# A change to a kernel

A Trainium2 kernel in Tile for eight cores. Each change is traced through the code before it is run; then its result is given, and at the end why.

## The inputs

From the reference program:

~~~python
D_MODEL = 1024
BATCH = 1
SEQ = 1024
DEPTH = 1
CTX_LEN = 256
GRID_W = 64
HEAD_DIM = 64
GQA_HEADS = 8
GQA_KV_HEADS = 2
GQA_GROUP = GQA_HEADS // GQA_KV_HEADS
DIFF_HEADS = 4
DIFF_V_DIM = 2 * HEAD_DIM
MIX_WIDTH = GQA_HEADS * HEAD_DIM + DIFF_HEADS * DIFF_V_DIM
A_Q_COLS = GQA_HEADS * HEAD_DIM
A_KV_COLS = GQA_KV_HEADS * HEAD_DIM
B_QK_COLS = DIFF_HEADS * 2 * HEAD_DIM
B_V_COLS = DIFF_HEADS * DIFF_V_DIM
QKV_COLS = A_Q_COLS + 2 * A_KV_COLS + 2 * B_QK_COLS + B_V_COLS
Q_BLOCK = 128
ROPE_THETA = 10000.0
N_EXPERTS = 32
TOP_K = 4
D_FF = D_MODEL
SWIGLU_ALPHA = 1.702
SWIGLU_LIMIT = 7.0
EXPERT_BLOCK = 128
N_MOD = 6
EPS = 1e-6
kernel_name = 'hybrid_gqa_diffattn_moe_dit_layer'
_drawn_inputs = setup_float32
def setup_float32(seed: int = 0) -> dict:
    key = jax.random.key(0)
    ks = jax.random.split(key, 21)
    f32 = jnp.float32
    nrm = lambda k, shape, s: jax.random.normal(k, shape, f32) * s
    return {
        'x': nrm(ks[0], (BATCH, SEQ, D_MODEL), 1.0),
        'c': nrm(ks[1], (BATCH, D_MODEL), 1.0),
        'ctx': nrm(ks[2], (BATCH, CTX_LEN, D_MODEL), 1.0),
        'c_ctx': nrm(ks[3], (D_MODEL,), 1.0),
        'w_ada': nrm(ks[4], (DEPTH, D_MODEL, N_MOD * D_MODEL), 0.5 * D_MODEL ** -0.5),
        'b_ada': nrm(ks[5], (DEPTH, N_MOD * D_MODEL), 0.02),
        'g_attn': 1.0 + nrm(ks[6], (DEPTH, D_MODEL), 0.05),
        'w_qkv': nrm(ks[7], (DEPTH, D_MODEL, QKV_COLS), D_MODEL ** -0.5),
        'gqa_q_norm': 1.0 + nrm(ks[8], (DEPTH, HEAD_DIM), 0.05),
        'gqa_k_norm': 1.0 + nrm(ks[9], (DEPTH, HEAD_DIM), 0.05),
        'diff_lambda': nrm(ks[10], (DEPTH, 4, HEAD_DIM), 0.1),
        'diff_subln': 1.0 + nrm(ks[11], (DEPTH, DIFF_V_DIM), 0.05),
        'w_o': nrm(ks[12], (DEPTH, MIX_WIDTH, D_MODEL), MIX_WIDTH ** -0.5),
        'g_ffn': 1.0 + nrm(ks[13], (DEPTH, D_MODEL), 0.05),
        'w_router': nrm(ks[14], (DEPTH, D_MODEL, N_EXPERTS), D_MODEL ** -0.5),
        'b_router': nrm(ks[15], (DEPTH, N_EXPERTS), 0.01),
        'w_in': nrm(ks[16], (DEPTH, N_EXPERTS, D_MODEL, 2 * D_FF), D_MODEL ** -0.5),
        'b_in': nrm(ks[17], (DEPTH, N_EXPERTS, 2 * D_FF), 0.02),
        'w_out': nrm(ks[18], (DEPTH, N_EXPERTS, D_FF, D_MODEL), D_FF ** -0.5),
        'b_out': nrm(ks[19], (DEPTH, N_EXPERTS, D_MODEL), 0.02),
        'g_final': 1.0 + nrm(ks[20], (D_MODEL,), 0.05),
    }
def setup_float32(seed=0):
    import zlib
    import numpy as np
    out = dict(_drawn_inputs(seed))
    spreads = {}
    factors = {'g_attn': 5.981,
     'gqa_q_norm': 8.0,
     'gqa_k_norm': 8.0,
     'diff_lambda': 3.655,
     'diff_subln': 3.831,
     'b_router': 21.079,
     'b_in': 23.407,
     'b_out': 29.661,
     'g_ffn': 3.292}
    for name, (base, spread) in spreads.items():
        noise = np.random.default_rng([zlib.crc32(name.encode()), seed]).standard_normal(out[name].shape)
        drawn = base * np.exp(spread * noise) if base else spread * noise
        out[name] = __import__('jax').numpy.asarray(drawn.astype(out[name].dtype))
    for name, factor in factors.items():
        out[name] = (out[name] * factor).astype(out[name].dtype)
    return out
def setup_inputs():
    return {k: jnp.asarray(v).astype(jnp.bfloat16) for k, v in setup_float32(0).items()}
~~~

## The kernel

This version passes the check below. Parts that the changes do not touch are left out, as marked.

~~~python
import math
import numpy as np
import concourse.bass as bass
from concourse import mybir
from concourse.engine_type import EngineType
F32 = mybir.dt.float32
BF = mybir.dt.bfloat16
FR = mybir.dt.float32r
F16 = mybir.dt.float16
U32 = mybir.dt.uint32
I32 = mybir.dt.int32
ALU = mybir.AluOpType
AF = mybir.ActivationFunctionType
AX = mybir.AxisListType
GROUPS = [list(range(8))]
EPS = 1e-6
TL = 64
CAP = 128 + TL
def input_shard_spec():
    ex = ("core_a", "core_b", "hbm")
    return {
        "w_in": (None, ex, None, None),
        "b_in": (None, ex, None),
        "w_out": (None, ex, None, None),
        "b_out": (None, ex, None),
    }
def _tables():
    rows = 1024 // 64
    row = np.repeat(np.arange(rows, dtype=np.float32), 64)
    col = np.tile(np.arange(64, dtype=np.float32), rows)
    inv = 10000.0 ** (-np.arange(16, dtype=np.float32) / 16)
    ang = np.stack([row[:, None] * inv, col[:, None] * inv], axis=1).astype(np.float32)
    cos, sin = np.cos(ang), np.sin(ang)
    c = np.stack([cos, cos], axis=2).reshape(1024, 64)
    s = np.stack([-sin, sin], axis=2).reshape(1024, 64)
    f = lambda a: a.reshape(8, 128, 64).transpose(1, 0, 2).reshape(128, 512)
    return np.concatenate([f(c), f(s)], axis=1).astype(np.float32)
def _consts():
    p = np.arange(128, dtype=np.float32)[:, None]
    j = np.tile(np.arange(8, dtype=np.float32)[None, :], (128, 1))
    one = np.ones_like(p)
    h, t = p // 64, p % 64
    return np.concatenate(
        [
            np.eye(128, dtype=np.float32),
            np.tile(np.arange(1, CAP + 1, dtype=np.float32)[None, :], (128, 1)),
# ... lines 47 to 57 left out
        ],
        axis=1,
    ).astype(np.float32)
def kernel(tc, ins, outs):
    nc = tc.nc
    V, A, P, T, S = nc.vector, nc.scalar, nc.gpsimd, nc.tensor, nc.sync
# ... lines 64 to 70 left out
    NCST = 128 + CAP + 128 + 17 + 6 + 6
    modrow_d = nc.dram_tensor("modrow", [32, 128], F32)
    h2_d = nc.dram_tensor("h2all", [1024, 1024], BF)
    y_d = nc.dram_tensor("ypart", [1280, 1024], BF)
    with tc.sbuf_pool(name="arena", bufs=1) as ar, tc.sbuf_pool(name="sm", bufs=1) as sm, tc.sbuf_pool(
        name="wk", bufs=2
    ) as wk:
        def at(name, shape, dt, off):
            return ar.tile(shape, dt, name=name, tag=name, offset=off)
        x_sb = at("x_sb", [128, 10, 1024], BF, 0)
        xT = at("xT", [128, 8, 1280], FR, 20480)
        wx = at("wx", [128, 8, 448], FR, 61440)
# ... lines 83 to 85 left out
        TC = at("TC", [128, 8, 2, 64], F32, 113152)
        TS = at("TS", [128, 8, 2, 64], F32, 117248)
        wa1 = at("wa1", [128, 8, 256], BF, 127488)
        wa2 = at("wa2", [128, 8, 512], BF, 131584)
        qk = at("qk", [128, 10, 4, 64], FR, 143872)
        qT = [at(f"qT{c}", [128, 1024], FR, 154272 + 4096 * c) for c in range(2)]
        kT = [at(f"kT{c}", [128, 1280], FR, 162464 + 5120 * c) for c in range(2)]
        vec = sm.tile([18, 128], BF, name="vec")
        vec2 = sm.tile([76, 128], BF, name="vec2")
        gq = sm.tile([128, 2, 64], BF, name="gq")
        idf = sm.tile([128, 128], F32, name="idf")
        xo = sm.tile([128, 1024], BF, name="xo")
        tabs = at("tabs", [128, 2, 8, 64], F32, 139776)
        cst = sm.tile([128, NCST - 128], F32, name="cst")
        dl = sm.tile([128, 4, 64], BF, name="dl")
        subg = sm.tile([128, 128], BF, name="subg")
        brt = sm.tile([128, 32], BF, name="brt")
        wrt = sm.tile([128, 8, 32], BF, name="wrt")
        idb = sm.tile([128, 128], BF, name="idb")
        idr = sm.tile([128, 128], FR, name="idr")
        idh = sm.tile([128, 128], F16, name="idh")
        trih = sm.tile([128, 128], F16, name="trih")
        onesh = sm.tile([128, 128], F16, name="onesh")
        half = sm.tile([128, 32], F32, name="half")
        zt = at("zt", [128, 1024], BF, 121344)
        warm = sm.tile([128, 1], F32, name="warm")
# ... lines 112 to 116 left out
        vcol = sm.tile([128, 76], F32, name="vcol")
        vc = sm.tile([128, 18], F32, name="vc")
        va = sm.tile([128, 10, 65], F16, name="va")
        vb = sm.tile([128, 10, 129], F16, name="vb")
        lam = sm.tile([128, 1], F32, name="lam")
        ss = sm.tile([128, 10], F32, name="ss")
        rs = sm.tile([128, 10], F32, name="rs")
        mods = sm.tile([128, 8, 5], F32, name="mods")
        m2r = sm.tile([4, 128], F32, name="m2r")
        av = sm.tile([128, 2, 8], F32, name="av")
        shh = sm.tile([128, 2, 8], F16, name="shh")
        bx = at("bx", [128, 448], F32, 123392)
        bc = at("bc", [128, 384], F32, 125184)
        s2 = sm.tile([128, 10, 2], F32, name="s2")
        r2 = sm.tile([128, 10, 2], F32, name="r2")
        mxp = sm.tile([128, 2, 8, 2], F32, name="mxp")
        mxb = sm.tile([128, 16 + 128], BF, name="mxb")
        m1x = sm.tile([128, 5], F32, name="m1x")
        def rsqrt(dst, src, n, scale):
            tmp = wk.tile([128, n], F32, name="rsq", tag=f"rsq{n}")
            V.tensor_scalar(tmp[:], src, scale, EPS, op0=ALU.mult, op1=ALU.add)
            return P.tensor_tensor(dst, tmp[:], half[:, 0:n], ALU.pow)
        pid = S.partition_id()
        kv = pid // 4
        dh = pid // 2
        wo = at("wo", [128, 8, 1024], BF, 20480)
        rowb = at("rowb", [128, 4, 1024], F32, 36864)
        boutb = at("boutb", [128, 4, 1024], BF, 53248)
        x1 = at("x1", [128, 1024], F32, 61440)
        gff = at("gff", [128, 1024], BF, 65536)
        gfi = at("gfi", [128, 1024], BF, 67584)
        chunks = {}
        def wsrc(e, kind, h):
            if kind < 2:
                return w_in[e, :, kind * 1024 + h * 512 : kind * 1024 + h * 512 + 512].rearrange("(k p) c -> p k c", p=128)
            return w_out[e, h * 512 : h * 512 + 512, :].rearrange("(k p) c -> p k c", p=128)
        def wshape(kind):
            return [128, 8, 512] if kind < 2 else [128, 4, 1024]
        wlist = [(e, kind, h) for e in range(4) for kind, h in ((0, 0), (1, 0), (0, 1), (1, 1), (2, 0), (2, 1))]
        def load_weights(i0, i1):
            for i in range(i0, i1):
                e, kind, h = wlist[i]
                chunks[wlist[i]] = at(f"wc{i}", wshape(kind), BF, 69632 + 8192 * (i % 10))
                S.dma_start(out=chunks[wlist[i]][:], in_=wsrc(e, kind, h))
        def pool_late(*fs):
            with tc.issue_after(last_pool[0].ins):
                for f in fs:
                    f()
        last_pool = [None]
        ORDER = {EngineType.PE, EngineType.Activation, EngineType.DVE, EngineType.SP}
        with tc.manual_schedule(engines=ORDER):
# ... lines 168 to 174 left out
            S.dma_start(out=xo[:], in_=x_in[bass.ds(pid * 128, 128), :])
            A.dma_start(out=x_sb[:, 0:2, :], in_=ctx_in.rearrange("(t p) d -> p t d", p=128))
            wqv = w_qkv.rearrange("(k p) c -> p k c", p=128)
            def wq_load(lo, w, src):
                return S.dma_start(out=wq[:, :, lo : lo + w], in_=wqv[:, :, bass.ds(src, w)])
# ... lines 180 to 182 left out
            wq_load(256, 64, kv * 64 + 640)
            wq_load(320, 128, dh * 128 + 1792)
            V.memset(warm[:], 0.0)
            V.memset(s2[:], 1.0)
            A.activation(warm[:], warm[:], AF.Exp)
            P.memset(half[:], -0.5)
            P.memset(onesh[:], 1.0)
            P.memset(zt[:], 0.0)
            for c in range(2):
                V.memset(qT[c][64:128, :].bitcast(F32), 0.0)
                P.memset(kT[c][64:128, :].bitcast(F32), 1.0)
            V.tensor_copy(idb[:], idf[:])
            V.tensor_copy(idr[:], idf[:])
            psa = tc.psum_pool(name="psa", bufs=1, reuse_waits="tile")
            pp = psa.__enter__()
            banks = dict(tp=(0, 1), mm=(2, 7), qkv=(3, 4), tq=(5, 6), sp=(0, 2), st=(4, 5, 6), s3=(4, 5, 6, 0, 1), th=(7,), pe=(2, 3, 0, 1), fl=(5,), a=(7,), b=(0, 1), h=(2, 3), c=(4,))
            turn = {}
            def pt_(name, shape, dt, tag):
                k = turn[tag] = turn.get(tag, -1) + 1
                bk = banks[tag]
                return pp.tile(shape, dt, name=f"{name}_{tag}{k}", tag=f"{name}_{tag}{k}", offset=2048 * bk[k % len(bk)])
            vps = pt_("vps", [128, 18], BF, "tp")
            T.transpose(vps[:], vec[:], idb[0:18, 0:18])
            V.tensor_copy(vc[:], vps[:])
            e1 = sm.tile([128, 16], F32, name="e1")
            A.activation(e1[:], vc[:, 0:16], AF.Exp, scale=-1.0)
            V.tensor_scalar(e1[:], e1[:], 1.0, None, op0=ALU.add)
            V.reciprocal(e1[:], e1[:])
            sf = sm.tile([128, 2, 8], F32, name="sf")
            V.tensor_tensor(sf[:].rearrange("p v k -> p (v k)"), vc[:, 0:16], e1[:], ALU.mult)
            sc4 = sm.tile([128, 8, 4], BF, name="sc4")
# ... lines 214 to 216 left out
            )
            mp = pt_("mp", [128, 2, 4], F32, "mm")
            for i in range(2):
                for k in range(8):
                    T.matmul(mp[:, i, :], wa1[:, k, i * 128 : i * 128 + 128], sc4[:, k, :], start=k == 0, stop=k == 7)
            m1s = sm.tile([128, 2, 4], F32, name="m1s")
# ... lines 223 to 232 left out
            tc.add_manual_dep(
# ... lines 234 to 239 left out
            for i in range(4):
                S.dma_start(
                    out=x_sb[:, 2 + 2 * i : 4 + 2 * i, :],
                    in_=x_in[256 * i : 256 * i + 256, :].rearrange("(t p) d -> p t d", p=128),
                )
# ... lines 245 to 253 left out
            S.dma_start(out=brt[:], in_=ins["b_router"][0].partition_broadcast(128))
            S.dma_start(out=wrt[:], in_=ins["w_router"][0].rearrange("(k p) c -> p k c", p=128))
            S.dma_start(
                out=y_d[:, :].rearrange("(a p) d -> p a d", p=128), in_=zt[:].unsqueeze(1).to_broadcast([128, 10, 1024])
            )
            P.memset(va[:, :, 64:65], 1.0)
            P.memset(vb[:, :, 128:129], 1.0)
            P.memset(mxb[:], 0.0)
            P.tensor_copy(idh[:], idf[:])
            def xpose(t):
                tp = pt_("tp", [128, 8, 128], BF, "tp")
                for k in range(8):
                    T.transpose(tp[:, k, :], x_sb[:, t, k * 128 : k * 128 + 128], idb[:])
                (V.tensor_copy if t in (1, 4, 8) else A.copy)(xT[:, :, t * 128 : t * 128 + 128], tp[:])
            for t in range(2):
                xpose(t)
            for t in range(2):
                A.activation(scr[:], x_sb[:, t, :], AF.Square, accum_out=ss[:, t : t + 1])
            gps = pt_("gps", [128, 8], BF, "tp")
            T.transpose(gps[:], vec2[0:8, :], idb[0:8, 0:8])
            V.tensor_copy(vcol[:, 0:8], gps[:])
            md = sm.tile([128, 16, 2], F32, name="md")
# ... lines 276 to 281 left out
            def bias(v, bt, c0):
                bp = pt_("bp", [128, 448], F32, "mm")
                for k in range(8):
                    T.matmul(
                        bp[:, 0 : 448 - c0],
                        shh[:, v, k : k + 1].to_broadcast([128, 128]),
                        wq[:, k, c0:448],
                        start=k == 0,
                        stop=k == 7,
                    )
                V.tensor_copy(bt[:], bp[:, 0 : 448 - c0]) if v else A.copy(bt[:], bp[:, 0 : 448 - c0])
            bias(1, bc, 64)
            for k in range(8):
                if k % 3 != 2:
                    A.mul(wcx[:, k, :], wq[:, k, 64:448], av[:, 1, k : k + 1])
                else:
                    V.tensor_scalar(wcx[:, k, :], wq[:, k, 64:448], av[:, 1, k : k + 1], None, op0=ALU.mult)
            bias(0, bx, 0)
            for k in range(8):
                if k < 2:
                    wxi = P.tensor_scalar(wx[:, k, :], wq[:, k, :], av[:, 0, k : k + 1], None, op0=ALU.mult)
                elif k < 5:
                    V.tensor_scalar(wx[:, k, :], wq[:, k, :], av[:, 0, k : k + 1], None, op0=ALU.mult)
                else:
                    A.mul(wx[:, k, :], wq[:, k, :], av[:, 0, k : k + 1])
            with tc.issue_after(wxi.ins):
# ... lines 308 to 321 left out
            ev = [0]
            def heads_t(t0, t1, chs, tag="tq"):
                n = t1 - t0
                for ch in chs:
                    tq = pt_("tq", [128, 512], F32, tag)
                    for j in range(n):
                        T.matmul(tq[0:64, j * 128 : j * 128 + 128], qk[:, t0 + j, ch, :], idr[:], start=True, stop=True)
                    off = (t0 if ch % 2 else t0 - 2) * 128
                    dst = (kT if ch % 2 else qT)[ch // 2]
                    A.copy(dst[0:64, off : off + n * 128], tq[0:64, 0 : n * 128])
            def rope(t0, half_, tab_c, tab_s, mid=None):
                c0 = 128 * half_
                t1_ = at(f"ropa{t0}{half_}", [128, 4, 128], F32, 12288 if half_ else (0, 12288)[t0 // 6])
                t2_ = at(f"ropb{t0}{half_}", [128, 4, 128], F32, 14336 if half_ else (2048, 14336)[t0 // 6])
                rr = rows[:, t0 : t0 + 4, c0 : c0 + 128]
                last_pool[0] = P.tensor_tensor(
# ... lines 338 to 342 left out
                if half_:
# ... lines 344 to 346 left out
                    for h in range(2):
                        for c in range(2):
                            V.tensor_tensor(o5[:, :, c, :, h, :], r5[:, :, c, :, 1 - h, :], s5[:, :, :, h, :], ALU.mult)
                else:
                    r5 = rr.rearrange("p t (b h f) -> p t b h f", h=2, f=16)
                    o5 = t2_[:].rearrange("p t (b h f) -> p t b h f", h=2, f=16)
# ... lines 353 to 363 left out
            jk = sm.tile([128, 64], F32, name="jk")
            def project(t):
                c0 = 64 if t < 2 else 0
                w = wcx if t < 2 else wx
                ps = pt_("ps", [128, 448], F32, "qkv")
                for k in range(8):
                    T.matmul(ps[:, 0 : 448 - c0], xT[:, k, t * 128 : t * 128 + 128], w[:, k, :], start=k == 0, stop=k == 7)
                V.scalar_tensor_tensor(
                    rows[:, t, c0:448],
                    ps[:, 0 : 448 - c0],
                    rs[:, t : t + 1],
                    (bc if t < 2 else bx)[:],
                    op0=ALU.mult,
                    op1=ALU.add,
                )
                for c in range(1 if t < 2 else 0, 2):
                    A.activation(jk[:], rv[:, t, c, :], AF.Square, accum_out=s2[:, t, c : c + 1])
            def norms(t0, t1):
                rsqrt(
                    r2[:, t0:t1].rearrange("p a b -> p (a b)"),
                    s2[:, t0:t1].rearrange("p a b -> p (a b)"),
                    2 * (t1 - t0),
                    1.0 / 64,
                )
            def rope_b(t0):
                u = t0 - 2
                rope(t0, 1, tabs[:, 0, u : u + 4].unsqueeze(2).to_broadcast([128, 4, 2, 64]), tabs[:, 1, u : u + 4])
            def rope_a(t0, mid=None):
                u = t0 - 2
                nv = rv[:, t0 : t0 + 4, 0:2, :]
                V.tensor_tensor(nv, nv, r2[:, t0 : t0 + 4].unsqueeze(3).to_broadcast([128, 4, 2, 64]), ALU.mult)
                rope(t0, 0, TC[:, u : u + 4], TS[:, u : u + 4], mid)
            def values(t0, t1):
                P.tensor_copy(va[:, t0:t1, 0:64], rv[:, t0:t1, 4, :])
                A.copy(vb[:, t0:t1, 0:128], rows[:, t0:t1, 320:448])
# ... lines 399 to 416 left out
            project(4)
            vps2f = pt_("vps2f", [128, 68], F32, "mm")
            T.matmul(vps2f[:], vec2[:], idb[0:76, 8:76], start=True, stop=True)
            V.tensor_copy(vcol[:, 8:76], vps2f[:])
            mp2 = pt_("mp2", [128, 4, 2], F32, "mm")
            for i in range(4):
                for k in range(8):
                    T.matmul(mp2[:, i, :], wa2[:, k, i * 128 : i * 128 + 128], sc4[:, k, 0:4:2], start=k == 0, stop=k == 7)
            m2s = sm.tile([128, 4, 2], F32, name="m2s")
            V.tensor_copy(m2s[:], mp2[:])
            m2 = sm.tile([128, 4], F32, name="m2")
# ... lines 428 to 432 left out
            norms(2, 6)
            m2p = pt_("m2p", [4, 128], F32, "mm")
            T.transpose(m2p[:], m2[:], idf[:])
            V.tensor_copy(m2r[:], m2p[:])
# ... lines 437 to 441 left out
            xpose(9)
            project(6)
            values(2, 6)
            project(7)
            heads_t(2, 6, (3, 2))
            rope_a(2)
            project(8)
            project(9)
            heads_t(2, 6, (1, 0))
            send = [sm.tile([128, 8, w], F16, name=f"send{w}") for w in (64, 128)]
            recv = [sm.tile([128, 8, w], F16, name=f"recv{w}") for w in (64, 128)]
            order = [(1, 0), (1, 1), (0, 0), (0, 1)]
            pts = [at(f"pt{n}", [128, 10, 512], F16, 10240 * (n % 2)) for n in range(4)]
            def row_max(s, j):
                c, h = order[s]
                i = 4 * h + 2 * (j // 3)
                sp = pt_("sp", [128, 1024], F32, "sp")
                if j % 3 < 2:
                    q = i + j % 3
                    for n in range(2):
                        T.matmul(
                            sp[:, n * 512 : n * 512 + 512],
                            qT[c][:, q * 128 : q * 128 + 128],
                            kT[c][:, n * 512 : n * 512 + 512],
                            start=True,
                            stop=True,
                        )
                    V.tensor_reduce(mxp[:, c, q, 0:1], sp[:], axis=AX.X, op=ALU.max)
                else:
                    for n in range(2):
                        T.matmul(
                            sp[:, n * 256 : n * 256 + 256],
                            qT[c][:, (i + n) * 128 : (i + n) * 128 + 128],
                            kT[c][:, 1024:1280],
                            start=True,
                            stop=True,
                        )
                    V.tensor_reduce(
                        mxp[:, c, i : i + 2, 1],
                        sp[:, 0:512].rearrange("p (n f) -> p n f", n=2),
                        axis=AX.X,
                        op=ALU.max,
                    )
            def set_max(s):
                c, h = order[s]
                j = c * 8 + 4 * h
                V.tensor_tensor(
                    mxb[:, 64 + j : 68 + j], mxp[:, c, 4 * h : 4 * h + 4, 0], mxp[:, c, 4 * h : 4 * h + 4, 1], ALU.max
                )
            def use_max(s):
                c, h = order[s]
                j = c * 8 + 4 * h
                rp = pt_("rp", [128, 512], F32, "st")
                for n in range(4):
                    T.matmul(rp[:, n * 128 : n * 128 + 128], mxb[:, j + n : j + n + 128], idb[:], start=True, stop=True)
                A.mul(qT[c][64:65, h * 512 : h * 512 + 512], rp[64:65, :], -1.0)
            def weigh(s, kt):
                c, h = order[s]
                st = pt_("st", [128, 512], F32, "s3" if s == 3 else "st")
                T.matmul(
                    st[:], kT[c][:, kt * 128 : kt * 128 + 128], qT[c][:, h * 512 : h * 512 + 512], start=True, stop=True
                )
                A.activation(pts[s][:, kt, :], st[:], AF.Exp, scale=0.125)
            late = []
            pos = []
            def mix_v(s, i):
                c, h = order[s]
                v, dv = ((va, 64), (vb, 128))[c]
                po = pt_("po", [128, 129], F32, "pe")[:] if s == 3 else pot[:, (4 * s + i) % 3, :]
                for kt in range(10):
                    T.matmul(
                        po[:, 0 : dv + 1], pts[s][:, kt, i * 128 : i * 128 + 128], v[:, kt, :], start=kt == 0, stop=kt == 9
                    )
                rec = wk.tile([128, 1], F32, name="rec", tag="rec")
                V.reciprocal(rec[:], po[:, dv : dv + 1])
                if s == 3 and i % 2:
                    A.mul(send[c][:, 4 * h + i, :], po[:, 0:dv], rec[:])
                elif s >= 2:
                    V.tensor_scalar(send[c][:, 4 * h + i, :], po[:, 0:dv], rec[:], None, op0=ALU.mult)
                else:
                    late.append((send[c][:, 4 * h + i, :], po[:, 0:dv], rec[:]))
            def scale_out():
                while late:
                    A.mul(*late.pop(0))
            def exchange(c, between=lambda: None):
                with tc.collective(replica_groups=GROUPS, shared_outs=[recv[c][:]], sems=1) as cc:
                    inc = cc.remote_dma_broadcast_einops(
                        recv[c][:], send[c][:], remote_sem=cc.sems[0], rearrange="R p S f -> S p R f"
                    )
                    between()
                    cc.wait_inc(cc.sems[0], inc, acquire=[recv[c][:]])
# ... lines 533 to 536 left out
            s4 = sm.tile([128, 4], F32, name="s4")
            r4 = sm.tile([128, 4], F32, name="r4")
            A2 = rowb[:, 2, :]
            wrf = sm.tile([128, 8, 32], FR, name="wrf")
            def diff_stats():
                V.scalar_tensor_tensor(dd[:], recv[1][:, 1:8:2, :], lam[:], recv[1][:, 0:8:2, :], op0=ALU.mult, op1=ALU.add)
                V.tensor_tensor(sqd[:], dd[:], dd[:], ALU.mult)
                V.tensor_reduce(s4[:], sqd[:], axis=AX.X, op=ALU.add)
                rsqrt(r4[:], s4[:], 4, 1.0 / 128)
            def diff_mix():
                V.tensor_scalar(r4[:], r4[:], 1.0 - lam_init, None, op0=ALU.mult)
                for hh in range(4):
                    V.scalar_tensor_tensor(
                        mix[:, 512 + hh * 128 : 640 + hh * 128],
                        dd[:, hh, :],
                        r4[:, hh : hh + 1],
                        subg[:],
                        op0=ALU.mult,
                        op1=ALU.mult,
                    )
            pieces = [(s, j) for s in range(4) for j in range(6)]
            def more_max(n):
                for _ in range(n):
                    if pieces:
                        row_max(*pieces.pop(0))
            rope_b(6)
            norms(6, 10)
            heads_t(6, 10, (3, 2))
            values(6, 10)
            S.dma_start(out=wo[:], in_=ins["w_o"][0].rearrange("(k p) c -> p k c", p=128))
            S.dma_start(
                out=rowb[:].rearrange("p a b -> p (a b)"),
                in_=modrow_d[:, :].flatten().partition_broadcast(128),
            )
            S.dma_start(out=gff[:], in_=ins["g_ffn"][0].partition_broadcast(128))
            S.dma_start(out=gfi[:], in_=ins["g_final"][:].partition_broadcast(128))
            S.dma_start(out=boutb[:], in_=b_out.partition_broadcast(128))
            load_weights(0, 10)
            more_max(6)
            set_max(0)
            rope_a(6, lambda: more_max(1))
            use_max(0)
            lp = sm.tile([128, 2, 64], F32, name="lp")
            ls = sm.tile([128, 2], F32, name="ls")
            lam_init = 0.8 - 0.6 * math.exp(0.0)
            for s in range(4):
                for kt in range(10):
                    weigh(s, kt)
                    if s < 3 and kt in (0, 1, 3, 4, 5):
                        more_max(1)
                    if s < 3 and kt == 5:
                        set_max(s + 1)
                    if s < 3 and kt == 7:
                        use_max(s + 1)
                    if s < 2 and kt == 9:
                        more_max(1)
                    if s == 0 and kt == 3:
                        heads_t(6, 10, (1, 0), "th")
                        pot = pt_("pot", [128, 3, 129], F32, "th")
                    if kt in (3, 5, 7, 9):
                        scale_out()
                    if s > 0 and kt in (2, 4, 6, 8):
                        mix_v(s - 1, kt // 2 - 1)
                    if s == 1 and kt == 6:
                        V.tensor_tensor(lp[:], dl[:, 0:4:2, :], dl[:, 1:4:2, :], ALU.mult)
                        V.tensor_reduce(ls[:], lp[:], axis=AX.X, op=ALU.add)
                        A.activation(ls[:], ls[:], AF.Exp)
                        V.tensor_tensor(lam[:], ls[:, 1:2], ls[:, 0:1], ALU.subtract)
                        V.tensor_scalar(lam[:], lam[:], -lam_init, None, op0=ALU.add)
                    if (s, kt) == (3, 7):
                        diff_stats()
                if s == 2:
                    exchange(1)
                    V.scalar_tensor_tensor(A2, A2, 1.0, gff[:], op0=ALU.add, op1=ALU.mult)
                    pool_late(lambda: P.tensor_copy(wrf[:], wrt[:]))
            for i in range(4):
                mix_v(3, i)
            exchange(0)
            diff_mix()
            fl = pt_("fl", [128, 512], F32, "fl")
            for _ in range(8):
                T.matmul(fl[:], idb[:], boutb[:, 0, 0:512], start=True, stop=True)
            gtok = sm.tile([128, 8, 4], F32, name="gtok")
            h2 = at("h2", [128, 1024], FR, 154272)
            h2b = [at(f"h2b{n}", [128, 512], BF, 162464 + 1024 * n) for n in range(2)]
            h2T = at("h2T", [128, 8, 128], FR, 158368)
            pws = [pt_(f"pw{n}", [128, 512], F32, "b") for n in range(2)]
            def project_out(kk):
                mt = pt_("mt", [128, 4, 128], F16, "a")
                for k in range(4):
                    kx = 4 * kk + k
                    T.transpose(mt[:, k, :], mix[:, kx * 128 : kx * 128 + 128], idh[:])
                V.tensor_copy(mixT[:, 4 * kk : 4 * kk + 4], mt[:])
                for n in range(2):
                    for k in range(4 * kk, 4 * kk + 4):
                        T.matmul(
                            pws[n][:], mixT[:, k, :], wo[:, k, n * 512 : n * 512 + 512], start=k == 4, stop=k == 3
                        )
# ... lines 635 to 637 left out
            s1 = sm.tile([128, 2], F32, name="s1")
            r1 = sm.tile([128, 1], F32, name="r1")
            sqx = at("sqx", [128, 1024], F32, 2048)
            xa = at("xa", [128, 1024], F32, 6144)
            for n in range(2):
# ... lines 643 to 645 left out
                A.activation(sqx[:, sl], x1[:, sl], AF.Square, accum_out=s1[:, n : n + 1])
            V.tensor_tensor(xa[:, 0:512], x1[:, 0:512], A2[:, 0:512], ALU.mult)
            V.tensor_tensor(s1[:, 0:1], s1[:, 0:1], s1[:, 1:2], ALU.add)
            rsqrt(r1[:], s1[:, 0:1], 1, 1.0 / 1024)
            V.tensor_tensor(xa[:, 512:1024], x1[:, 512:1024], A2[:, 512:1024], ALU.mult)
            lg = pt_("lg", [128, 32], F32, "c")
            for n in range(2):
                sl = slice(n * 512, n * 512 + 512)
                V.scalar_tensor_tensor(h2[:, sl], xa[:, sl], r1[:], rowb[:, 1, sl], op0=ALU.mult, op1=ALU.add)
                A.copy(h2b[n][:], h2[:, sl].bitcast(F32))
            for n in range(2):
                ht = pt_("ht", [128, 4, 128], F32, "h")
                for k in range(4):
                    kx = 4 * n + k
                    T.matmul(ht[:, k, :], h2[:, kx * 128 : kx * 128 + 128], idr[:], start=True, stop=True)
                V.tensor_copy(h2T[:, 4 * n : 4 * n + 4], ht[:])
            for k in range(8):
                T.matmul(lg[:], h2T[:, k, :], wrf[:, k, :], start=k == 0, stop=k == 7)
            with tc.collective(replica_groups=GROUPS, shared_outs=[h2_d[:, :], gtok[:]], sems=2) as cc:
                def send_h(n):
                    return cc.remote_dma_broadcast_einops(
                        h2_d[:, 512 * n : 512 * n + 512], h2b[n][:], remote_sem=cc.sems[0], repeat="R p f -> S (R p) f"
                    )
                h_in = [send_h(0)]
                lgs = sm.tile([128, 32], F32, name="lgs")
                V.tensor_tensor(lgs[:], lg[:], brt[:], ALU.add)
                m8 = sm.tile([128, 8], F32, name="m8")
                V.max(m8[:], lgs[:])
                ngm = sm.tile([128, 1], F32, name="ngm")
                V.tensor_scalar(ngm[:], m8[:, 0:1], -1.0, None, op0=ALU.mult)
                ex = sm.tile([128, 32], F32, name="ex")
                A.activation(ex[:], lgs[:], AF.Exp, bias=ngm[:])
                gsum = sm.tile([128, 1], F32, name="gsum")
# ... lines 679 to 681 left out
                gates_in = cc.remote_dma_broadcast_einops(
                    gtok[:], ex[:], remote_sem=cc.sems[1], rearrange="R p (S e) -> S p R e", sizes=dict(e=4)
                )
                h_in.append(send_h(1))
# ... lines 686 to 688 left out
            bl1 = sm.tile([128, 32], F32, name="bl1")
# ... lines 690 to 696 left out
            ptok = sm.tile([128, 8, 4], F32, name="ptok")
            ptok2 = sm.tile([128, 8, 4], F32, name="ptok2")
            mskh = sm.tile([128, 9, 4], F16, name="mskh")
            P.memset(mskh[:, 8, :], 0.0)
            meta = sm.tile([128, 8, 4, 4], F16, name="meta")
            iota_h = sm.tile([128, CAP + TL], F16, name="iota_h")
            nrf = sm.tile([128, 1], F32, name="nrf")
            nri = sm.tile([128, 1], I32, name="nri")
            cnt = sm.tile([128, 4], F32, name="cnt")
            cmp6 = sm.tile([128, 6], F32, name="cmp6")
            pool_late(
                lambda: P.tensor_copy(iota_h[:, 0:CAP], iota1),
                lambda: P.tensor_copy(iota_h[:, CAP : CAP + TL], iota1[:, 128:CAP]),
                lambda: P.tensor_copy(trih[:], cst[:, CAP : CAP + 128]),
                lambda: P.tensor_copy(meta[:, :, :, 0], pcol.unsqueeze(2).to_broadcast([128, 8, 4])),
                lambda: P.tensor_copy(meta[:, :, :, 1], jcol.unsqueeze(2).to_broadcast([128, 8, 4])),
                lambda: P.tensor_copy(meta[:, :, :, 3], rcol.unsqueeze(2).to_broadcast([128, 8, 4])),
            )
            psm = tc.psum_pool(name="psm", bufs=1, reuse_waits="tile")
            pp = psm.__enter__()
            mbanks = dict(hp=(0, 1, 2), yp=(3, 4), tx=(5, 6), mp=(7, 3))
            mturn = {}
            def pm_(name, shape, dt, tag):
                k = mturn[tag] = mturn.get(tag, -1) + 1
                bk = mbanks[tag]
                return pp.tile(shape, dt, name=f"{name}m{k}", tag=f"{name}m{k}", offset=2048 * bk[k % len(bk)])
            V.tensor_scalar(mskh[:, 0:8, :], gtok[:], 0.0, None, op0=ALU.is_gt)
            V.tensor_copy(meta[:, :, :, 2], gtok[:])
            cp = pm_("cp", [128, 9, 4], F32, "mp")
            T.matmul(cp[:], trih[:], mskh[:], start=True, stop=False)
            for j in range(8):
                T.matmul(
# ... lines 729 to 738 left out
            def ew(name, shape, dt, off):
                uid[0] += 1
                return at(f"{name}_{uid[0]}", shape, dt, off)
            def slots(e, pt, base):
                sh = ew("S", [128, 8, CAP + TL], F16, base)
                for j in range(8):
                    V.tensor_scalar(sh[:, j, :], iota_h[:], pt[:, j, e : e + 1], None, op0=ALU.is_equal)
                return sh
            def small(name, e, shape, dt):
                if mode[0] == "m":
                    return sm.tile(shape, dt, name=f"{name}{e}")
                return wk.tile(shape, dt, name=name, tag="x" + name)
            def entries(e, sh):
# ... lines 752 to 758 left out
                if m < 128:
                    V.memset(ms[:, 1], 0.0)
                    V.tensor_copy(ms[:, 0], mpp[:, 0])
                    V.tensor_copy(ms[0:m, 1], mpp[0:m, 1])
                else:
                    V.tensor_copy(ms[:], mpp[:])
                gi = small("gi", e, [128, 2], F32)
                V.tensor_tensor(gi[:], ms[:, :, 0], ms[:, :, 1], ALU.add)
                ig = small("ig", e, [128, 2], U32)
                V.tensor_scalar(ig[:], gi[:], -1.0, 0.0, op0=ALU.add, op1=ALU.max)
                return ms, ig
            def fetch(ig, base):
                xg = []
                for b, n in ((0, 128), (1, TL)):
                    xg.append(ew("xg", [128, 1024], BF, base + 4096 + 2048 * b))
                    P.indirect_dma_start(
                        out=xg[b][0:n, :],
                        out_offset=None,
                        in_=h2_d[:, :],
                        in_offset=bass.IndirectOffsetOnAxis(ap=ig[0:n, b : b + 1], axis=0),
                    )
                return xg
            def targets(e, ms):
                un = small("un", e, [128, 2], F32)
                V.scalar_tensor_tensor(un[:], ms[:, :, 0], 0.0, spare, op0=ALU.is_equal, op1=ALU.mult)
                rw = small("rw", e, [128, 2], F32)
                V.tensor_tensor(rw[:], ms[:, :, 3], mulc, ALU.mult)
                V.tensor_tensor(rw[:], rw[:], un[:], ALU.add)
                isx = small("isx", e, [128, 2], U32)
                V.tensor_tensor(isx[:], rw[:], hadd, ALU.add)
                hg = small("hg", e, [128, 2], F32)
                V.tensor_scalar(hg[:], ms[:, :, 2], 0.5, None, op0=ALU.mult)
                return isx, hg
            def columns(xg, base):
                xgT = ew("xgT", [128, 8, CAP], BF, base + 8192)
                for kk in range(2):
                    tpx = pm_("tpx", [128, 4, CAP], BF, "tx")
                    for b, n in ((0, 128), (1, TL)):
                        for k in range(4):
                            kx = kk * 4 + k
                            T.transpose(
                                tpx[:, k, 128 * b : 128 * b + n], xg[b][0:n, kx * 128 : kx * 128 + 128], idb[0:n, 0:n]
                            )
                    (A.copy if kk else V.tensor_copy)(xgT[:, kk * 4 : kk * 4 + 4, :], tpx[:])
                return xgT
            def hidden(e, f, getw, xgT, act):
# ... lines 805 to 810 left out
                xgl = wk.tile([128, CAP], F32, name="xgl")
# ... lines 812 to 814 left out
                th = wk.tile([128, CAP], F32, name="th")
                A.activation(th[:], xgl[:], AF.Tanh, scale=0.851)
                xl = wk.tile([128, CAP], F32, name="xl")
                V.tensor_scalar(xl[:], hp[:, 1, :], bl1[:, e * 8 + f : e * 8 + f + 1], 8.0, op0=ALU.add, op1=ALU.min)
                tt = wk.tile([128, CAP], F32, name="tt")
                V.scalar_tensor_tensor(tt[:], th[:], 1.0, xgl[:], op0=ALU.add, op1=ALU.mult)
                V.scalar_tensor_tensor(act[:, f, :], xl[:], -6.0, tt[:], op0=ALU.max, op1=ALU.mult)
            def scatter(view, idx, src):
                P.indirect_dma_start(
                    out=view,
                    out_offset=bass.IndirectOffsetOnAxis(ap=idx, axis=0),
                    in_=src,
                    in_offset=None,
                    compute_op=ALU.add,
                )
            def gated_bias(e, ms):
                bg = ew("bg", [128, 1024], BF, 14336)
                A.mul(bg[:], boutb[:, e, :], ms[:, 0, 2:3])
                bt = ew("bt", [128, 512], BF, 16384)
                for n in range(2):
                    q = slice(n * TL, n * TL + TL)
                    A.mul(bt[q, :], boutb[q, e, n * 512 : n * 512 + 512], ms[q, 1, 2:3])
                return bg, bt
            def out_main(e, getw, act, tg, gb):
                isx, hg = tg
                yb = ew("yb", [128, 1024], BF, 18432)
                for n in range(2):
                    sl = slice(n * 512, n * 512 + 512)
                    yp = pm_("yp", [128, 512], F32, "yp")
                    for f in range(8):
                        T.matmul(yp[:], act[:, f, 0:128], getw(2, f // 4)[:, f % 4, sl], start=f == 0, stop=f == 7)
                    V.scalar_tensor_tensor(yb[:, sl], yp[:], hg[:, 0:1], gb[0][:, sl], op0=ALU.mult, op1=ALU.add)
                scatter(y_d[:, :], isx[:, 0:1], yb[:])
# ... lines 848 to 864 left out
            x1c = [sm.tile([128, 512], F32, name=f"x1c{c}") for c in range(2)]
            gt2c = sm.tile([128, 512], F32, name="gt2c")
            gfc = sm.tile([128, 512], BF, name="gfc")
            pair = sm.tile([128, 128], F32, name="pair")
            for h in range(2):
                q, sl = slice(64 * h, 64 * h + 64), slice(512 * h, 512 * h + 512)
                pool_late(
                    lambda: P.tensor_copy(gt2c[q, :], rowb[q, 3, sl]),
                    lambda: P.tensor_copy(gfc[q, :], gfi[q, sl]),
                    lambda: P.tensor_tensor(pair[:, 64 * h : 64 * h + 64], idf[:, 0:64], idf[:, 64:128], ALU.add),
                )
            lists = {}
            xgs = {}
            def plan(e):
                lists[e] = entries(e, slots(e, ptok, 21504 + 4096 * e))
# ... lines 880 to 886 left out
            for e in range(4):
                base = 154272 if e % 2 else 0
                nb = 0 if e % 2 else 154272
                def getw(kind, h):
                    return chunks[e, kind, h]
                act = ew("act", [128, 8, CAP], BF, base + 11264)
                for f in range(8):
                    hidden(e, f, getw, xgT, act)
                    if e == 0 and f == 0:
                        plan(3)
                        tgs = [targets(i, lists[i][0]) for i in range(4)]
                    if f == 1 and e in (1, 2):
                        xgs[e + 1] = fetch(lists[e + 1][1], nb)
                    if f == 3 and e == 1:
                        V.tensor_reduce(nrf[:], cnt[:], axis=AX.X, op=ALU.max)
                        V.tensor_scalar(cmp6[:], capr, nrf[:], None, op0=ALU.is_lt)
                        V.tensor_reduce(nrf[:], cmp6[:], axis=AX.X, op=ALU.add)
                        V.tensor_copy(nri[:], nrf[:])
                    if f == 4:
                        gb = gated_bias(e, lists[e][0])
                    if f == 6 and e == 0:
                        for c in range(2):
                            for h in range(2):
# ... lines 910 to 913 left out
                if e == 3:
                    out_tail(e, getw, act, tgs[e], gb)
                    out_main(e, getw, act, tgs[e], gb)
                else:
                    xgT = columns(xgs[e + 1], nb)
                    out_main(e, getw, act, tgs[e], gb)
# ... lines 920 to 928 left out
                        def getw(kind, h):
                            if (kind, h) not in cur:
                                if (kind, h) != (1, h) and kind < 2 or (kind, h) == (2, 0):
                                    cur.clear()
                                w = ew("wf", wshape(kind), BF, 21504 + 8192 * (kind % 2 if kind < 2 else h))
                                S.dma_start(out=w[:], in_=wsrc(e, kind, h))
                                cur[kind, h] = w
                            return cur[kind, h]
# ... lines 937 to 955 left out
            s9 = sm.tile([128, 2], F32, name="s9")
            r9 = sm.tile([128, 2], F32, name="r9")
# ... lines 958 to 977 left out
            for c in range(2):
                yf = pp.tile([128, 512], F32, name="yf", tag="yf")
# ... lines 980 to 986 left out
                sp = pp.tile([128, 1], F32, name="sp9", tag="sp9")
# ... lines 988 to 1004 left out
~~~

## The check

Each version is built for the chip and then run in the instruction-level simulator with its race detector on. The run must end, and the outputs must be finite and agree with the reference within bounds. A version can fail by a data race, a semaphore race, a deadlock, NaN or inf, wrong values, a read of memory that it has not written, or a refusal by the build. The simulator fills memory that was never written with NaN and refuses most reads of bytes that still belong to an earlier tile. Tile gives a tile its slot at its first write; tiles of one tag take their slots in the order in which the code first writes them, while other ready work may be reordered; a deadlock over slots is found when the kernel is built.

## Change 1, to the kernel above

~~~diff
--- before.py
+++ after.py
@@ -129,7 +129,7 @@
         bc = at("bc", [128, 384], F32, 125184)
         s2 = sm.tile([128, 10, 2], F32, name="s2")
         r2 = sm.tile([128, 10, 2], F32, name="r2")
-        mxp = sm.tile([128, 2, 8, 2], F32, name="mxp")
+        mxp = sm.tile([128, 2, 8, 3], F32, name="mxp")
         mxb = sm.tile([128, 16 + 128], BF, name="mxb")
         m1x = sm.tile([128, 5], F32, name="m1x")
         def rsqrt(dst, src, n, scale):
@@ -195,7 +195,7 @@
             V.tensor_copy(idr[:], idf[:])
             psa = tc.psum_pool(name="psa", bufs=1, reuse_waits="tile")
             pp = psa.__enter__()
-            banks = dict(tp=(0, 1), mm=(2, 7), qkv=(3, 4), tq=(5, 6), sp=(0, 2), st=(4, 5, 6), s3=(4, 5, 6, 0, 1), th=(7,), pe=(2, 3, 0, 1), fl=(5,), a=(7,), b=(0, 1), h=(2, 3), c=(4,))
+            banks = dict(tp=(0, 1), mm=(2, 7), qkv=(3, 4), tq=(5, 6), sp=(0, 1, 2), st=(3, 4, 5), s3=(3, 4, 5, 0, 1), th=(6, 7), po=(6, 7), pe=(2, 3, 4, 6), fl=(7,), a=(7,), b=(0, 1), h=(2, 3), c=(4,))
             turn = {}
             def pt_(name, shape, dt, tag):
                 k = turn[tag] = turn.get(tag, -1) + 1
@@ -454,19 +454,18 @@
             pts = [at(f"pt{n}", [128, 10, 512], F16, 10240 * (n % 2)) for n in range(4)]
             def row_max(s, j):
                 c, h = order[s]
-                i = 4 * h + 2 * (j // 3)
-                sp = pt_("sp", [128, 1024], F32, "sp")
-                if j % 3 < 2:
-                    q = i + j % 3
-                    for n in range(2):
-                        T.matmul(
-                            sp[:, n * 512 : n * 512 + 512],
-                            qT[c][:, q * 128 : q * 128 + 128],
-                            kT[c][:, n * 512 : n * 512 + 512],
-                            start=True,
-                            stop=True,
-                        )
-                    V.tensor_reduce(mxp[:, c, q, 0:1], sp[:], axis=AX.X, op=ALU.max)
+                i = 4 * h + 2 * (j // 5)
+                sp = pt_("sp", [128, 512], F32, "sp")
+                if j % 5 < 4:
+                    q, n = i + j % 5 // 2, j % 2 if j < 5 else (j - 5) % 2
+                    T.matmul(
+                        sp[:],
+                        qT[c][:, q * 128 : q * 128 + 128],
+                        kT[c][:, n * 512 : n * 512 + 512],
+                        start=True,
+                        stop=True,
+                    )
+                    V.tensor_reduce(mxp[:, c, q, n : n + 1], sp[:], axis=AX.X, op=ALU.max)
                 else:
                     for n in range(2):
                         T.matmul(
@@ -477,17 +476,15 @@
                             stop=True,
                         )
                     V.tensor_reduce(
-                        mxp[:, c, i : i + 2, 1],
-                        sp[:, 0:512].rearrange("p (n f) -> p n f", n=2),
+                        mxp[:, c, i : i + 2, 2],
+                        sp[:].rearrange("p (n f) -> p n f", n=2),
                         axis=AX.X,
                         op=ALU.max,
                     )
             def set_max(s):
                 c, h = order[s]
                 j = c * 8 + 4 * h
-                V.tensor_tensor(
-                    mxb[:, 64 + j : 68 + j], mxp[:, c, 4 * h : 4 * h + 4, 0], mxp[:, c, 4 * h : 4 * h + 4, 1], ALU.max
-                )
+                V.tensor_reduce(mxb[:, 64 + j : 68 + j], mxp[:, c, 4 * h : 4 * h + 4, :], axis=AX.X, op=ALU.max)
             def use_max(s):
                 c, h = order[s]
                 j = c * 8 + 4 * h
@@ -507,7 +504,7 @@
             def mix_v(s, i):
                 c, h = order[s]
                 v, dv = ((va, 64), (vb, 128))[c]
-                po = pt_("po", [128, 129], F32, "pe")[:] if s == 3 else pot[:, (4 * s + i) % 3, :]
+                po = pt_("po", [128, 129], F32, "pe" if s == 3 else "po")
                 for kt in range(10):
                     T.matmul(
                         po[:, 0 : dv + 1], pts[s][:, kt, i * 128 : i * 128 + 128], v[:, kt, :], start=kt == 0, stop=kt == 9
@@ -554,7 +551,7 @@
                         op0=ALU.mult,
                         op1=ALU.mult,
                     )
-            pieces = [(s, j) for s in range(4) for j in range(6)]
+            pieces = [(s, j) for s in range(4) for j in range(10)]
             def more_max(n):
                 for _ in range(n):
                     if pieces:
@@ -572,9 +569,15 @@
             S.dma_start(out=gfi[:], in_=ins["g_final"][:].partition_broadcast(128))
             S.dma_start(out=boutb[:], in_=b_out.partition_broadcast(128))
             load_weights(0, 10)
-            more_max(6)
+            keep = pt_("keep", [128, 512], F32, "fl")
+            def keep_warm(n):
+                for _ in range(n):
+                    T.matmul(keep[:], idr[:], kT[1][:, 0:512], start=True, stop=True)
+            for n in range(10):
+                more_max(1)
+                keep_warm(1 + n % 2)
             set_max(0)
-            rope_a(6, lambda: more_max(1))
+            rope_a(6, lambda: more_max(2))
             use_max(0)
             lp = sm.tile([128, 2, 64], F32, name="lp")
             ls = sm.tile([128, 2], F32, name="ls")
@@ -582,33 +585,38 @@
             for s in range(4):
                 for kt in range(10):
                     weigh(s, kt)
-                    if s < 3 and kt in (0, 1, 3, 4, 5):
-                        more_max(1)
+                    if s < 3:
+                        more_max((1, 2, 1, 1, 1, 2, 0, 0, 0, 0)[kt])
                     if s < 3 and kt == 5:
                         set_max(s + 1)
                     if s < 3 and kt == 7:
                         use_max(s + 1)
-                    if s < 2 and kt == 9:
+                    if s < 2 and kt >= 8:
                         more_max(1)
                     if s == 0 and kt == 3:
                         heads_t(6, 10, (1, 0), "th")
-                        pot = pt_("pot", [128, 3, 129], F32, "th")
-                    if kt in (3, 5, 7, 9):
+                    if kt in ((2, 3, 4, 5) if s == 2 else (3, 5, 7, 9)):
                         scale_out()
-                    if s > 0 and kt in (2, 4, 6, 8):
+                    if s in (1, 3) and kt in (2, 4, 6, 8):
                         mix_v(s - 1, kt // 2 - 1)
+                    if s == 2 and kt in (1, 2, 3, 4):
+                        mix_v(1, kt - 1)
+                    if s == 2 and kt == 6:
+                        exchange(1)
+                        pool_late(lambda: P.tensor_copy(wrf[:], wrt[:]))
+                    if s == 0 and kt == 9:
+                        pool_late(
+                            lambda: P.tensor_scalar(A2, A2, 1.0, 1.0, op0=ALU.add, op1=ALU.mult),
+                            lambda: P.tensor_tensor(A2, A2, gff[:], ALU.mult),
+                        )
                     if s == 1 and kt == 6:
                         V.tensor_tensor(lp[:], dl[:, 0:4:2, :], dl[:, 1:4:2, :], ALU.mult)
                         V.tensor_reduce(ls[:], lp[:], axis=AX.X, op=ALU.add)
                         A.activation(ls[:], ls[:], AF.Exp)
                         V.tensor_tensor(lam[:], ls[:, 1:2], ls[:, 0:1], ALU.subtract)
                         V.tensor_scalar(lam[:], lam[:], -lam_init, None, op0=ALU.add)
-                    if (s, kt) == (3, 7):
+                    if (s, kt) == (3, 5):
                         diff_stats()
-                if s == 2:
-                    exchange(1)
-                    V.scalar_tensor_tensor(A2, A2, 1.0, gff[:], op0=ALU.add, op1=ALU.mult)
-                    pool_late(lambda: P.tensor_copy(wrf[:], wrt[:]))
             for i in range(4):
                 mix_v(3, i)
             exchange(0)
~~~

### Trace

1. The diff, hunk by hunk.
 - `mxp` grows from [128,2,8,2] to [128,2,8,3] F32, which is 64 more bytes per partition.
 - `banks`: `sp` (0,1,2), `st` (3,4,5), `s3` (3,4,5,0,1), `th` (6,7), new `po` (6,7), `pe` (2,3,4,6), `fl` (7).
 - `row_max`: one bank per piece, ten pieces per step in place of six. The context maximum goes to column 2.
 - `set_max`: a `tensor_reduce` over three columns into BF `mxb`.
 - `mix_v`: its own `po` tile per call instead of the slots of `pot`.
 - `pieces`: 40 entries.
 - `keep_warm`: matmuls into a bank 7 tile, interleaved with ten pieces. The rope callback now takes two pieces.
 - Main loop: new counts for `more_max`, `scale_out` and `mix_v(1, ·)`; `exchange(1)` at (2,6); the A2 product moved to Pool at (0,9); `diff_stats` at (3,5).

2. Do the ten pieces fill every element of `mxp`? With h=0, j=0..3 gives i=0, q=0,0,1,1 and n=0,1,0,1. j=4 writes `mxp[:, c, 0:2, 2]`. j=5 gives i=2, q=2 and n=(5-5)%2=0. j=6,7,8 give (2,1),(3,0),(3,1), and j=9 writes columns 2 of q=2,3. With h=1 the same pattern starts at i=4. All 4×3 elements are written, and keys 0..511, 512..1023 and 1024..1279 are covered.

3. Are the maxima complete before each `set_max`? Ten pieces run before `set_max(0)`. The body that calls the rope callback is partly left out. Under the old schedule 6+1+5=12 pieces were needed by `set_max(1)`, so one call is consistent. New: 10+2=12, then step 0 adds 1+2+1+1+1+2=8, giving 20 at kt=5. kt 8 and 9 add two (22); step 1 adds 8 (30) before `set_max(2)`, then two (32); step 2 adds 8 (40) before `set_max(3)`. Each count meets its need exactly.

4. Are the operands of early pieces ready? Pieces 10 and 11 use `order[1]`=(1,1): `qT[1]` blocks 4..7, filled by `heads_t(6, 10, (3, 2))` ahead of them. Piece 20, the first with c=0, runs at (0,8), after `heads_t(6, 10, (1, 0), "th")` at (0,3). Could row 64 of `qT` already hold a negated maximum? `use_max(s+1)` writes only the 512 columns of its own (c,h), after all ten pieces of that pair. That order holds.

5. `set_max` as a reduction: input [128,4,3] F32 in SBUF, output [128,4] BF in SBUF, axis X, op max. VectorE reduces along the free dimension. The result is a selected value rounded to BF, as the old `tensor_tensor` max rounded it; nothing is summed. Would a precision check of the builder object to a BF output? The printed lines show no such check for max, so only a small doubt remains.

6. PSUM turnover. Every `sp` tile is 512 F32, one bank, and its only reader is the DVE reduction issued right after it. `keep` takes bank 7; its writers are PE matmuls that end before `set_max(0)`. At (0,3) `th` tile 0 takes bank 6 and tile 1 bank 7, both copied out by ScalarE. `po` tile 0 takes bank 6 at (1,2), behind that copy.

7. Can the `po` rotation close a cycle with `late`? Step 1: mixes at kt 2,4,6,8 and flushes at 3,5,7,9, so tile 2 (bank 6, kt 6) follows the flush of tile 0 (kt 3). Step 2: mix at kt 1, then kt 2 flushes it before mixing tile 5 in bank 7; kt 3 flushes before tile 6 in bank 6; kt 5 flushes the last. Every release precedes the next writer in code order on the ordered engines. At most one `rec` is pending when another is made, within `bufs=2`.

8. End of the loop. The `s3` tiles take banks 3,4,5,0,1 twice; `sp` last used 0..2 at (2,5). `mix_v(2, ·)` takes banks 6,7,6,7. `pe` takes 2,3,4,6: weigh 5 and weigh 6 held 3 and 4, and `mix_v(2,2)` held 6; all their readers come earlier. `fl` takes 7 after `mix_v(2,3)`, then `a` takes 7, `b` 0 and 1, `h` 2 and 3, `c` 4. No live pair shares a bank.

9. Does `pts` survive the new schedule? `pts[2]` shares offset 0 with `pts[0]`, last read at (1,8), and is first written at (2,0). `pts[3]` shares 10240 with `pts[1]`, last read at (2,4), and starts at (3,0). Closed.

10. `exchange(1)` at (2,6) reads `send[1]`, whose rows come from steps 0 and 1. Mix (1,3) is at kt 4 and its `A.mul` at kt 5, so all eight rows are written. Could the move hang a core? The send needs nothing after (2,6), and `diff_stats` at (3,5) waits for `recv[1]` with every peer's send already possible. `lam` is ready from (1,6). The declarations of `dd` and `sqd` are left out, and `pts[2]` stays live past both places.

11. A2 on Pool. `P.tensor_scalar(A2, A2, 1.0, 1.0, op0=ALU.add, op1=ALU.mult)` gives (A2+1), then the product with `gff`: the same value as the removed DVE line. Operands are SBUF, which GpSimd may access. `rowb` and `gff` are loaded by DMAs issued earlier in the code, so Tile orders the reads. The GPSIMD page of the Trainium skill warns that cores are not ordered against each other across partitions; both operations are per partition. The reader `V.tensor_tensor(xa...A2)` comes later and carries a dependency.

12. `keep_warm` reads `idr` and `kT[1][:, 0:512]`, bytes that `row_max` also reads, with rows 64..127 set to 1.0. Its output has no reader and shares no accumulation group. Its output is 512 columns, one bank.

13. Nothing followed to a failure. The riskiest new access is the send at (2,6), closed by `kt in ((2, 3, 4, 5) if s == 2 ...)`, which flushes the last row at kt 5. Next is the bank 6/7 rotation, closed in step 7. The remaining doubt is the BF reduction and the hidden declarations. The forecast is a pass.

Verdict before the run: it passes the check (chance of passing: 84 in 100).

### Result

The version passed the check.

## Why change 1 passed

A near version deadlocked:

~~~text
concourse.bass_interp.DeadlockException: Deadlock detected!
Tile wo_157 (needed by I-683, InstDMACopy from kernel.py::563) is waiting for a slot of tag 'wo' (without tag= or offset=, a tile's tag is its name) of pool 'arena' (bufs=1); live tiles on the bytes of that tag's free slots: xT_104.
Tile ropa21_534 (needed by I-536, InstTensorTensor from kernel.py::337) is waiting for a slot of tag 'ropa21' (without tag= or offset=, a tile's tag is its name) of pool 'arena' (bufs=1); live tiles on the bytes of that tag's free slots: x_sb_103.
[cut]
~~~

From that version to this one:

~~~diff
--- before.py
+++ after.py
@@ -573,5 +573,5 @@
             def keep_warm(n):
                 for _ in range(n):
-                    T.matmul(keep[:], idb[:], x_sb[:, 9, 0:512], start=True, stop=True)
+                    T.matmul(keep[:], idr[:], kT[1][:, 0:512], start=True, stop=True)
             for n in range(10):
                 more_max(1)
~~~

The place easiest to break is the operand of `keep_warm`, because reading a tile keeps its arena bytes occupied. `x_sb` is 10·1024·2 = 20480 bytes at offset 0. `rope` places `ropa21` at 12288 (2048 bytes), inside it.

The near version read `x_sb[:, 9, 0:512]` in matmuls issued after `heads_t(2, 6, (3, 2))`. PE keeps code order under `tc.manual_schedule`, so `x_sb` could be released only after that `heads_t`. It transposes `qk`, which the rope presumably writes (those lines are left out), and the rope could not start: "ropa21_534 ... live tiles on the bytes of that tag's free slots: x_sb_103". That closes the cycle. `wo` at 20480 lies on `xT`, whose last readers `project(8)` and `project(9)` follow the same stalled `heads_t`; hence, likely, the message's other line.

The passing version's `T.matmul(keep[:], idr[:], kT[1][:, 0:512], ...)` reads `idr` from `sm` and `kT[1]` at 167584, which `row_max` and `weigh` read later anyway. No earlier tile's life is stretched. The message shows that a live tile withholds its bytes from a later tile; that a tile stays live until its last access is how Tile releases tiles.

On a chip. No chip run of this version is shown, and a pass in the simulator leaves that open.

The trace in hindsight. The forecast was right, but step 12 approved `keep_warm` by data, bank and accumulation only. It never asked which tile's slot the read keeps occupied, which is what the near version broke.

Step 1 is false in "The context maximum goes to column 2": `heads_t` puts tile t at `kT` column 128·t, so context tiles 0 and 1 fill columns 0 to 255, and 1024 to 1279 hold tiles 8 and 9. Coverage is unaffected.

The piece counts 12, 20, 30 and 40 recount correctly. Step 3 leaned on the left-out callback lines of `rope`, step 10 on the hidden `dd` and `sqd`. The pass settles both in the simulator, and the doubt in step 5 about the builder and the BF maximum.

To carry over. When filler matmuls are added to a queue held in code order, check that each operand's tile is not the one whose bytes an earlier-needed tile takes over; a late read of it can make that queue wait for itself.
